# Moving the last filter-spectrum butterfly into the Hyena product step, and splitting the final row-norm scaling between two engines

A Trainium2 kernel in raw Bass, reviewed for correctness before it was run.

## The reference

~~~python
import math
import jax
import jax.numpy as jnp
from jax import lax
import numpy as np
D_MODEL = 1024
BATCH = 1
SEQ = 128
DEPTH = 1
DEC_BATCH = 1
DEC_SEQ = 1024
PAST_LEN = 128
GRID_W = 64
D_MIX = D_MODEL
D_HY = D_MIX // 2
D_ML = D_MIX - D_HY
ML_HEADS = 4
ML_HD = D_ML // ML_HEADS
CHUNK = 128
HY_BANDS = 16
HY_EMB = 2 * HY_BANDS + 1
HY_FFN = 64
HY_DECAY_TARGET = 1e-2
HY_FAST_DECAY_PCT = 0.3
HY_SLOW_DECAY_PCT = 1.5
HY_MIN_DECAY = math.log(HY_DECAY_TARGET) / HY_SLOW_DECAY_PCT
HY_MAX_DECAY = math.log(HY_DECAY_TARGET) / HY_FAST_DECAY_PCT
D_FF = 2816
N_GATES = 4 * ML_HEADS
N_IN = 3 * D_HY + 4 * D_ML + N_GATES
N_MOD = 6 * D_MODEL
EPS = 1e-6
F32 = jnp.float32
kernel_name = 'hyena_mlstm_prefix_diffusion_step'
def _rmsnorm(x, w):
    xf = x.astype(F32)
    y = xf * lax.rsqrt(jnp.mean(xf * xf, axis=-1, keepdims=True) + EPS)
    return (y * w.astype(F32)).astype(x.dtype)
def _dwconv1d(u, w, b):
    up = jnp.pad(u, ((0, 0), (1, 1), (0, 0)))
    return up[:, :-2] * w[0] + up[:, 1:-1] * w[1] + up[:, 2:] * w[2] + b
def _dwconv2d(u, w, b):
    y = lax.conv_general_dilated(u, w[:, :, None, :].astype(u.dtype), (1, 1), 'SAME',
                                 dimension_numbers=('NHWC', 'HWIO', 'NHWC'),
                                 feature_group_count=u.shape[-1])
    return y + b
def _hyena_kernel(L, w1, b1, w2, b2, w3, b3, w4, freq):
    t = jnp.linspace(0.0, 1.0, L, dtype=F32)[:, None]
    wpos = (2.0 * math.pi / L) * jnp.arange(L, dtype=F32)[:, None]
    bands = jnp.linspace(1e-4, HY_BANDS - 1, HY_BANDS, dtype=F32)[None, :]
    z = jnp.concatenate([t, jnp.cos(bands * wpos), -jnp.sin(bands * wpos)], axis=-1)
    fr = freq.astype(F32)
    h = jnp.sin(fr * (z @ w1.astype(F32) + b1.astype(F32)))
    h = jnp.sin(fr * (h @ w2.astype(F32) + b2.astype(F32)))
    h = jnp.sin(fr * (h @ w3.astype(F32) + b3.astype(F32)))
    h = h @ w4.astype(F32)
    deltas = jnp.linspace(HY_MIN_DECAY, HY_MAX_DECAY, D_HY, dtype=F32)
    decay = jnp.exp(-t * jnp.abs(deltas)[None, :])
    h = h * jnp.concatenate([decay, decay], axis=-1)
    hf, hb = h[:, :D_HY], h[:, D_HY:]
    k = jnp.concatenate([hf, jnp.zeros((1, D_HY), F32), hb[:0:-1]], axis=0)
    return k / jnp.sum(jnp.abs(k), axis=0, keepdims=True)
def _hyena(u, p):
    dt = u.dtype
    B, L, _ = u.shape
    u = _dwconv1d(u, p['hy_conv_w'], p['hy_conv_b']).astype(F32)
    x0, x1, v = jnp.split(u, 3, axis=-1)
    v = v * x1
    k = _hyena_kernel(L, *p['hy_filt'])
    n = 2 * L
    y = jnp.fft.irfft(jnp.fft.rfft(v, n=n, axis=1) * jnp.fft.rfft(k, n=n, axis=0)[None],
                      n=n, axis=1)[:, :L]
    y = (y + p['hy_bias'].astype(F32) * v) * x0
    return y.astype(dt)
def _mlstm_scan(q, k, v, i_pre, f_pre, C0, n0, m0):
    B, L, H, dh = q.shape
    nc = L // CHUNK
    def chunks(a):
        a = a.reshape((B, nc, CHUNK) + a.shape[2:])
        return jnp.moveaxis(jnp.moveaxis(a, 1, 0), 3, 2)
    causal = jnp.tril(jnp.ones((CHUNK, CHUNK), dtype=bool))
    def step(carry, xs):
        C, n, m = carry
        qc, kc, vc, ic, lfc = xs
        b = jnp.cumsum(lfc, axis=-1)
        dmat = jnp.where(causal, b[..., :, None] - b[..., None, :] + ic[..., None, :], -jnp.inf)
        inter = b + m[..., None]
        m_t = jnp.maximum(inter, jnp.max(dmat, axis=-1))
        s = jnp.einsum('bhtd,bhsd->bhts', qc, kc) * jnp.exp(dmat - m_t[..., None])
        w_inter = jnp.exp(inter - m_t)
        num = jnp.einsum('bhts,bhse->bhte', s, vc) + w_inter[..., None] * jnp.einsum('bhed,bhtd->bhte', C, qc)
        den = jnp.sum(s, axis=-1) + w_inter * jnp.einsum('bhd,bhtd->bht', n, qc)
        h = num / jnp.maximum(jnp.abs(den), jnp.exp(-m_t))[..., None]
        b_end = b[..., -1]
        w_log = b_end[..., None] - b + ic
        m_new = jnp.maximum(b_end + m, jnp.max(w_log, axis=-1))
        w_s = jnp.exp(w_log - m_new[..., None])
        w_c = jnp.exp(b_end + m - m_new)
        C_new = w_c[..., None, None] * C + jnp.einsum('bhs,bhse,bhsd->bhed', w_s, vc, kc)
        n_new = w_c[..., None] * n + jnp.einsum('bhs,bhsd->bhd', w_s, kc)
        return (C_new, n_new, m_new), h
    xs = (chunks(q), chunks(k), chunks(v), chunks(i_pre), chunks(jax.nn.log_sigmoid(f_pre)))
    (C, n, m), hs = lax.scan(step, (C0.astype(F32), n0.astype(F32), m0.astype(F32)), xs)
    h = jnp.swapaxes(jnp.moveaxis(hs, 0, 1), 2, 3).reshape(B, L, H, dh)
    return h, C, n, m
def _mlstm(u, g, p, C0, n0, m0):
    dt = u.dtype
    B, L, _ = u.shape
    qk = jax.nn.silu(_dwconv1d(u[..., :2 * D_ML], p['ml_conv_w'], p['ml_conv_b']).astype(F32))
    q = qk[..., :D_ML].reshape(B, L, ML_HEADS, ML_HD)
    k = qk[..., D_ML:].reshape(B, L, ML_HEADS, ML_HD) * (ML_HD ** -0.5)
    v = u[..., 2 * D_ML:3 * D_ML].astype(F32).reshape(B, L, ML_HEADS, ML_HD)
    o = u[..., 3 * D_ML:].astype(F32)
    i_f, f_f, i_b, f_b = jnp.split(g.astype(F32), 4, axis=-1)
    h_f, Cf, nf, mf = _mlstm_scan(q, k, v, i_f, f_f, C0[:, 0], n0[:, 0], m0[:, 0])
    h_b, Cb, nb, mb = _mlstm_scan(q[:, ::-1], k[:, ::-1], v[:, ::-1], i_b[:, ::-1], f_b[:, ::-1],
                                  C0[:, 1], n0[:, 1], m0[:, 1])
    h = h_f + h_b[:, ::-1]
    h = h * lax.rsqrt(jnp.mean(h * h, axis=-1, keepdims=True) + EPS)
    h = h * p['ml_norm_w'].astype(F32).reshape(ML_HEADS, ML_HD)
    y = h.reshape(B, L, D_ML) * jax.nn.sigmoid(o)
    return (y.astype(dt), jnp.stack([Cf, Cb], axis=1), jnp.stack([nf, nb], axis=1),
            jnp.stack([mf, mb], axis=1))
def _layer(x, mod, p, C0, n0, m0, rows):
    B, L, _ = x.shape
    shift_m, scale_m, gate_m, shift_f, scale_f, gate_f = jnp.split(mod, 6, axis=-1)
    h = _rmsnorm(x, p['norm_mix_w']) * (1 + scale_m) + shift_m
    proj = h @ p['w_in']
    u_hy = proj[..., :3 * D_HY]
    u_ml = proj[..., 3 * D_HY:3 * D_HY + 4 * D_ML]
    g_ml = proj[..., 3 * D_HY + 4 * D_ML:] + p['b_gate']
    y_hy = _hyena(u_hy, p)
    y_ml, C, n, m = _mlstm(u_ml, g_ml, p, C0, n0, m0)
    x = x + gate_m * (jnp.concatenate([y_hy, y_ml], axis=-1) @ p['w_out'])
    h = _rmsnorm(x, p['norm_ffn_w']) * (1 + scale_f) + shift_f
    up = (h @ p['ffn_w_up']).reshape(B, rows, L // rows, 2 * D_FF)
    up = _dwconv2d(up, p['ffn_conv_w'], p['ffn_conv_b']).reshape(B, L, 2 * D_FF)
    a, val = jnp.split(up, 2, axis=-1)
    x = x + gate_f * ((jax.nn.silu(a) * val) @ p['ffn_w_down'])
    return x, C, n, m
def setup_inputs(seed: int = 0) -> dict:
    key = jax.random.key(seed)
    ks = jax.random.split(key, 34)
    def nrm(i, shape, scale):
        return jax.random.normal(ks[i], shape, F32) * scale
    f_bias = jnp.linspace(3.0, 6.0, ML_HEADS, dtype=F32)
    z_h = jnp.zeros((ML_HEADS,), F32)
    gate_base = jnp.concatenate([z_h, f_bias, z_h, f_bias])
    return {
        'x_prompt': nrm(0, (BATCH, SEQ, D_MODEL), 1.0),
        'x_sample': nrm(1, (DEC_BATCH, DEC_SEQ, D_MODEL), 1.0),
        'state_mlstm_C': nrm(2, (DEC_BATCH, DEPTH, 2, ML_HEADS, ML_HD, ML_HD), 0.1),
        'state_mlstm_n': nrm(3, (DEC_BATCH, DEPTH, 2, ML_HEADS, ML_HD), 0.5),
        'state_mlstm_m': nrm(4, (DEC_BATCH, DEPTH, 2, ML_HEADS), 0.5),
        'c': nrm(5, (DEC_BATCH, D_MODEL), 1.0),
        'c_ctx': nrm(6, (D_MODEL,), 1.0),
        'ada_w': nrm(7, (DEPTH, D_MODEL, N_MOD), 0.5 * D_MODEL ** -0.5),
        'ada_b': nrm(8, (DEPTH, N_MOD), 0.02),
        'norm_mix_w': 1.0 + nrm(9, (DEPTH, D_MODEL), 0.05),
        'w_in': nrm(10, (DEPTH, D_MODEL, N_IN), D_MODEL ** -0.5),
        'b_gate': gate_base[None, :] + nrm(11, (DEPTH, N_GATES), 0.1),
        'hy_conv_w': nrm(12, (DEPTH, 3, 3 * D_HY), 3 ** -0.5),
        'hy_conv_b': nrm(13, (DEPTH, 3 * D_HY), 0.02),
        'hy_filt_w1': nrm(14, (DEPTH, HY_EMB, HY_FFN), HY_EMB ** -0.5),
        'hy_filt_b1': nrm(15, (DEPTH, HY_FFN), 0.1),
        'hy_filt_w2': nrm(16, (DEPTH, HY_FFN, HY_FFN), HY_FFN ** -0.5),
        'hy_filt_b2': nrm(17, (DEPTH, HY_FFN), 0.1),
        'hy_filt_w3': nrm(18, (DEPTH, HY_FFN, HY_FFN), HY_FFN ** -0.5),
        'hy_filt_b3': nrm(19, (DEPTH, HY_FFN), 0.1),
        'hy_filt_w4': nrm(20, (DEPTH, HY_FFN, 2 * D_HY), HY_FFN ** -0.5),
        'hy_freq': 1.0 + nrm(21, (DEPTH, HY_FFN), 0.1),
        'hy_bias': nrm(22, (DEPTH, D_HY), 1.0),
        'ml_conv_w': nrm(23, (DEPTH, 3, 2 * D_ML), 3 ** -0.5),
        'ml_conv_b': nrm(24, (DEPTH, 2 * D_ML), 0.02),
        'ml_norm_w': 1.0 + nrm(25, (DEPTH, D_ML), 0.05),
        'w_out': nrm(26, (DEPTH, D_MIX, D_MODEL), D_MIX ** -0.5),
        'norm_ffn_w': 1.0 + nrm(27, (DEPTH, D_MODEL), 0.05),
        'ffn_w_up': nrm(28, (DEPTH, D_MODEL, 2 * D_FF), D_MODEL ** -0.5),
        'ffn_conv_w': nrm(29, (DEPTH, 3, 3, 2 * D_FF), 1.0 / 3.0),
        'ffn_conv_b': nrm(30, (DEPTH, 2 * D_FF), 0.02),
        'ffn_w_down': nrm(31, (DEPTH, D_FF, D_MODEL), D_FF ** -0.5),
        'final_norm_w': 1.0 + nrm(32, (D_MODEL,), 0.05),
    }
def reference(x_prompt, x_sample, state_mlstm_C, state_mlstm_n, state_mlstm_m, c, c_ctx,
              ada_w, ada_b, norm_mix_w, w_in, b_gate, hy_conv_w, hy_conv_b,
              hy_filt_w1, hy_filt_b1, hy_filt_w2, hy_filt_b2, hy_filt_w3, hy_filt_b3, hy_filt_w4,
              hy_freq, hy_bias, ml_conv_w, ml_conv_b, ml_norm_w, w_out, norm_ffn_w,
              ffn_w_up, ffn_conv_w, ffn_conv_b, ffn_w_down, final_norm_w):
    rows_lat = x_sample.shape[1] // GRID_W
    bp = x_prompt.shape[0]
    zC = jnp.zeros((bp, 2, ML_HEADS, ML_HD, ML_HD), F32)
    zn = jnp.zeros((bp, 2, ML_HEADS, ML_HD), F32)
    zm = jnp.zeros((bp, 2, ML_HEADS), F32)
    xp, xs = x_prompt, x_sample
    new_C, new_n, new_m = [], [], []
    for l in range(DEPTH):
        p = {
            'norm_mix_w': norm_mix_w[l], 'w_in': w_in[l], 'b_gate': b_gate[l],
            'hy_conv_w': hy_conv_w[l], 'hy_conv_b': hy_conv_b[l],
            'hy_filt': (hy_filt_w1[l], hy_filt_b1[l], hy_filt_w2[l], hy_filt_b2[l],
                        hy_filt_w3[l], hy_filt_b3[l], hy_filt_w4[l], hy_freq[l]),
            'hy_bias': hy_bias[l], 'ml_conv_w': ml_conv_w[l], 'ml_conv_b': ml_conv_b[l],
            'ml_norm_w': ml_norm_w[l], 'w_out': w_out[l], 'norm_ffn_w': norm_ffn_w[l],
            'ffn_w_up': ffn_w_up[l], 'ffn_conv_w': ffn_conv_w[l], 'ffn_conv_b': ffn_conv_b[l],
            'ffn_w_down': ffn_w_down[l],
        }
        mod_ctx = (jax.nn.silu(c_ctx) @ ada_w[l] + ada_b[l])[None, None, :]
        mod_lat = (jax.nn.silu(c) @ ada_w[l] + ada_b[l])[:, None, :]
        xp, Cl, nl, ml = _layer(xp, mod_ctx, p, zC, zn, zm, 1)
        new_C.append(Cl)
        new_n.append(nl)
        new_m.append(ml)
        xs, _, _, _ = _layer(xs, mod_lat, p, state_mlstm_C[:, l], state_mlstm_n[:, l],
                             state_mlstm_m[:, l], rows_lat)
    y_prompt = _rmsnorm(xp, final_norm_w)
    y_sample = _rmsnorm(xs, final_norm_w)
    new_mlstm_C = jnp.stack(new_C, axis=1)
    new_mlstm_n = jnp.stack(new_n, axis=1)
    new_mlstm_m = jnp.stack(new_m, axis=1)
    return (y_prompt, y_sample, new_mlstm_C, new_mlstm_n, new_mlstm_m)
_drawn_inputs = setup_inputs
def setup_inputs(seed=0):
    import zlib
    import numpy as np
    out = dict(_drawn_inputs(seed))
    spreads = {}
    factors = {'state_mlstm_C': 8.0,
     'state_mlstm_n': 8.0,
     'state_mlstm_m': 8.0,
     'hy_conv_b': 6.642,
     'hy_filt_b1': 8.0,
     'hy_filt_b2': 6.21,
     'hy_filt_b3': 5.882,
     'hy_freq': 8.0,
     'ml_norm_w': 8.0,
     'norm_ffn_w': 4.347,
     'ffn_conv_b': 8.0}
    for name, (base, spread) in spreads.items():
        noise = np.random.default_rng([zlib.crc32(name.encode()), seed]).standard_normal(out[name].shape)
        drawn = base * np.exp(spread * noise) if base else spread * noise
        out[name] = jnp.asarray(drawn.astype(out[name].dtype))
    for name, factor in factors.items():
        out[name] = (out[name] * factor).astype(out[name].dtype)
    return out
~~~

## The kernel before

This version passed the check below.

Parts that the change does not touch are left out, as marked.

~~~python
import math
from contextlib import ExitStack
import numpy as np
import concourse.bass as bass
from concourse import mybir
F32 = mybir.dt.float32
F32R = mybir.dt.float32r
ALU = mybir.AluOpType
ACT = mybir.ActivationFunctionType
P = 128
D = 1024
KD = D // P
LS, LP = 1024, 128
T = LS + LP
NB, BW = 3, 384
assert NB * BW == T
DH = 512
CH = DH // P
HEADS, HD = 4, 128
DFF = 2816
JF = DFF // P
QOFF, KOFF, VOFF, OOFF, GOFF = 3 * DH, 4 * DH, 5 * DH, 6 * DH, 7 * DH
W_IN_UNITS = [DH, DH + 256, 2 * DH, 2 * DH + 256, 0, 256] + [QOFF + 256 * i for i in range(4)]
W_IN_UNITS += [OOFF + 256, VOFF, VOFF + 256, OOFF]
GATES = 16
EPS = 1e-6
UNIT = 2048
WIDE = UNIT + KD * GATES
NT = T // P
ROWS = 64
PK = HEADS * NT
PA = {}
# ... lines 33 to 43 left out
NPAR = 256 + 440
FROWS = 110
# ... lines 46 to 99 left out
class WeightRing:
    def __init__(self, nc, ph, mem, used_at, ahead=0, first=0):
        self.nc, self.mem, self.ahead, self.first = nc, mem, ahead, first
        self.raw_in = [ph.sem(f"weights_loaded{i}") for i in range(2)]
# ... lines 104 to 148 left out
def cols(u, width):
    return u.rearrange("p (k c) -> p k c", c=width)
def product(nc, banks, w_hi, w_lo, x_hi, x_lo, chunks, first=True, last=True):
    ins = None
    for n, k in enumerate(chunks):
        wh, wl = w_hi(k), w_lo(k)
        begin, end = first and n == 0, last and n == len(chunks) - 1
        for i, out in enumerate(banks):
            ins = nc.tensor.matmul(out, wh, x_hi(k, i), start=begin, stop=False)
# ... lines 158 to 162 left out
class Phase:
# ... lines 164 to 181 left out
    def sb(self, name, shape, dt=F32, side="left", align=32):
        return self.ctx.enter_context(self.nc.sbuf_tensor(f"{self.name}_{name}", shape, dt, side=side, align_bytes=align))
    def sem(self, name):
        self.sems.append(self.sem_ctx.enter_context(self.nc.semaphore(f"{self.name}_{name}")))
# ... lines 186 to 189 left out
class RowNorm:
    def __init__(self, nc, io, ph):
        self.nc, self.io = nc, io
        self.x = ph.sb("x", [P, NT, D])
        self.square = ph.sb("square", [P, D])
        self.sum_sq, self.mean_sq, self.root, self.rstd = (ph.sb(n, [P, NT]) for n in ("sum_sq", "mean_sq", "root", "rstd"))
    def semaphores(self, ph):
        self.x_in = [ph.sem(f"x_in{t}") for t in range(NT)]
        self.summed = ph.sem("squares_summed")
        self.means = ph.sem("mean_squares")
        self.roots = ph.sem("roots")
        self.rstds = ph.sem("rstds")
    def load(self, sp, g, tiles=None):
        for t in (range(3 * g, 3 * g + 3) if tiles is None else tiles):
            src = self.io["x_sample"][0, t * P:(t + 1) * P, :] if t < 8 else self.io["x_prompt"][0]
            sp.dma_start(self.x[:, t, :], src).then_inc(self.x_in[t], 16)
    def squares(self, act, t):
        act.wait_ge(self.x_in[t], 16)
        if t:
            act.wait_ge(self.summed, t)
        self.nc.scalar.activation(self.square[:], self.x[:, t, :], ACT.Square, accum_out=self.sum_sq[:, t:t + 1])\
            .then_inc(self.summed, 1)
    def mean(self, dve, g):
        s = slice(3 * g, 3 * g + 3)
        dve.wait_ge(self.summed, 3 * g + 3)
        self.nc.vector.tensor_scalar(self.mean_sq[:, s], self.sum_sq[:, s], 1.0 / D, EPS, ALU.mult, ALU.add).then_inc(self.means, 1)
    def take_root(self, act, g):
        s = slice(3 * g, 3 * g + 3)
        act.wait_ge(self.means, g + 1)
        self.nc.scalar.activation(self.root[:, s], self.mean_sq[:, s], ACT.Sqrt).then_inc(self.roots, 1)
    def invert(self, dve, g):
        s = slice(3 * g, 3 * g + 3)
        dve.wait_ge(self.roots, g + 1)
        self.nc.vector.reciprocal(self.rstd[:, s], self.root[:, s]).then_inc(self.rstds, 1)
    def scale(self, act, g):
        act.wait_ge(self.rstds, g + 1)
        for t in range(3 * g, 3 * g + 3):
            self.nc.scalar.activation(self.x[:, t, :], self.x[:, t, :], ACT.Copy, scale=self.rstd[:, t:t + 1])
GAP = 2
WT = T + GAP
HT = WT + GAP
PROMPT = slice(LS + GAP, WT)
GROUPS = ((0, 1, 2), (3, 4, 5, 6), (7, 8))
PIECES = ((0, 384), (384, 896), (896, WT))
def gathered(a):
    return a[:, 896:HT].rearrange("p (t c) -> p t c", c=P + GAP)[:, :, 0:P]
FULL = 6
ADA_RING = 3
def project_memory(nc, ph):
    return dict(ada=ph.sb("ada", [P, ADA_RING, UNIT]))
def project_and_hyena(nc, io, mem, dram, x, h_hi, h_lo, stage, first_memory, spec_out, last_out):
    ST = 2
    CHUNKS = len(GROUPS) * KD
    with Phase(nc, "hyx1") as early:
        x1 = early.sb("x1", [P, CH, WT])
    with Phase(nc, "hyf") as mid:
        vs = mid.sb("v_spectrum", [P, 8, DH // 2])
        cross = mid.sb("cross", [P, 8, DH // 2])
        ks = mid.sb("k_spectrum", [P, 8, DH // 2])
        v_hi = mid.sb("v_hi", [P, NT, DH], F32R)
        v_lo = mid.sb("v_lo", [P, NT, DH], F32R)
# ... lines 251 to 267 left out
    with Phase(nc, "proj") as ph:
# ... lines 269 to 295 left out
        odd = ph.sem("odd_copied")
        read = ph.sem("sums_read")
        folded = ph.sem("folded")
        spectrum_out = ph.sem("spectrum_out")
# ... lines 300 to 347 left out
        DIRS = (slice(0, PK), slice(64, 64 + PK))
        ROWS_OF = (slice(0, HEADS), slice(32, 32 + HEADS))
# ... lines 350 to 354 left out
        NQ = QOFF // P
# ... lines 356 to 376 left out
        CONV = ("x1", "hv", "x0", "q", "k")
        STORED = ("hv", "x0", "q", "k", "tokens")
# ... lines 379 to 382 left out
        GATE_UNIT = units.index(OOFF + 256)
        TURN_GATES = last_item(GATE_UNIT) + 1
# ... lines 385 to 455 left out
        INVERSE = ((1, 2 * P), (0, UNIT), (1, UNIT))
        def tiles(at_):
            return (cross, vs) if at_ % 2 == 0 else (vs, cross)
        def by_two(a):
# ... lines 460 to 462 left out
        def _(sp):
# ... lines 464 to 468 left out
            for i in range(2):
                sp.wait_ge(spec_out[i], 32)
            for k in range(ADA_RING):
                load_ada(k)
            def store(n):
# ... lines 474 to 495 left out
                sp.dma_start(dst[:, LS:T], src[:, PROMPT]).then_inc(sem, 16)
            def load_spectrum(kt):
                if kt < 0:
                    sp.wait_ge(gated, CH)
                    sp.dma_start(by_two(ks)[:, 0:2], dram["kt_prompt"]).then_inc(k_in, 16)
                else:
                    sp.wait_ge(folded, kt + 1)
                    sp.wait_ge(spec_out[kt % 2], 32)
                    sp.dma_start(ks[:], dram["kt"][kt]).then_inc(k_in, 16)
            def store_spectrum(kt):
                sp.wait_ge(folded, kt + 2)
                if kt < 0:
                    sp.dma_start(dram["yp"], by_two(vs)[:, 0:2]).then_inc(spectrum_out, 16)
                else:
                    sp.dma_start(dram["ys"][kt], tiles(kt)[0][:]).then_inc(spectrum_out, 16)
            def load_inverse(e):
                if e:
# ... lines 513 to 519 left out
            def load_y(g):
# ... lines 521 to 529 left out
                for kt in range(2):
                    src = dram["ys"][2 * kt + c // 2]
                    sp.dma_start(dst[:, kt], src[:, 4 * p:4 * p + 4, (c % 2) * P:(c % 2 + 1) * P]).then_inc(y_in, 16)
            def load_block(c):
                if c:
# ... lines 535 to 686 left out
        def _(pe):
# ... lines 688 to 745 left out
            def sums(h):
# ... lines 747 to 749 left out
                else:
                    pe.wait_ge(read, h)
                ch, cl = c_hi[:].rearrange("p (b k) -> p b k", k=P), c_lo[:].rearrange("p (b k) -> p b k", k=P)
                if h == 0:
# ... lines 754 to 767 left out
            def transform_back(g):
                pe.wait_ge(y_lo_done, g + 1)
                pe.wait_ge(i_lo_done, 1 if g == 0 else 2 if g <= CH else 3)
                if g == 0:
                    pe.wait_ge(read, 9)
                elif g >= 2:
                    if g - 2 <= CH:
# ... lines 775 to 965 left out
                    split_unit_hi(next_unit)
                if not constants_first(n):
                    convolution(n, 2)
                gate_exponents(n)
                if n == 28:
                    act.wait_ge(w_out_in, 32)
                    for i in range(2):
                        weigh_rows(nc, mem, mem["w_raw"][:, i, :], w_out_weighed)
                    act.wait_ge(w_out_weighed, 2)
                    nc.scalar.activation(mem["w_hi"][:, 1, :], mem["w_raw"][:, 1, :], ACT.Copy).then_inc(w_out_hi, 1)
        @blk.vector
        def _(dve):
            tt, stt = nc.vector.tensor_tensor, nc.vector.scalar_tensor_tensor
            for i in range(2):
                a = 3 * 512 * i + P
                nc.vector.memset(flat[:, a - 1:a], 0.0).then_inc(zeros_set, 1)
                nc.vector.memset(flat[:, a + WT:a + WT + 1], 0.0).then_inc(zeros_set, 1)
            for h in (h_hi, h_lo):
                nc.vector.memset(h[:, :, LS:LS + GAP].bitcast(F32), 0.0).then_inc(zeros_set, 1)
            for n in range(CHUNKS):
                g, k = n // KD, n % KD
                dve.wait_ge(turned, n + 1)
                if n >= FULL:
                    wait_lo(dve, n - FULL)
                w = P * len(GROUPS[g])
                parts = ((0, w, 0),) if g < 2 else ((0, P, 0), (P, 2 * P, 1))
                for a, z, j in parts:
                    ins = nc.vector.tensor_scalar(full[n % FULL][:, a:z], ps[:, 6 + n % 2, a:z], mem["gain_mix"][:, k, j:j + 1],
                                                  mem["mod"][:, k, j:j + 1], ALU.mult, ALU.add)
                ins.then_inc(full_done, 1)
                if n >= 2 and lo_splitter(n - 2) == "dve":
                    split_chunk_lo(nc.vector, n - 2)
            split_chunk_lo(nc.vector, CHUNKS - 1)
            step = Chain(dve, step_sem)
            def prompt_products():
                dve.wait_ge(sums_done, 1)
                dve.wait_ge(k_in, 16)
                (ka, kb), t, v = (by_two(ks)[:, i, :] for i in range(2)), by_two(cross), by_two(vs)
                step.do(tt(t[:, 0], ps[:, 6, :], ka, ALU.mult))
                step.do(tt(t[:, 1], ps[:, 7, :], kb, ALU.mult))
                step.do(tt(t[:, 2], ps[:, 6, :], kb, ALU.mult))
                step.do(tt(t[:, 3], ps[:, 7, :], ka, ALU.mult))
                dve.sem_inc(read, 1)
                step.do(tt(v[:, 0], t[:, 0], t[:, 1], ALU.subtract))
                step.do(tt(v[:, 1], t[:, 2], t[:, 3], ALU.add))
                dve.sem_inc(folded, 1)
            def combine_sums(r):
                sums = by_two(tiles(r // 2)[0])
                top, low = sums[:, 2 * (r % 2), :], sums[:, 2 * (r % 2) + 1, :]
                dve.wait_ge(odd, r + 1)
                step.do(tt(top, ps[:, 6, :], low, ALU.add))
                tt(low, ps[:, 6, :], low, ALU.subtract).then_inc(read, 1)
            def fold_products(r):
                at_ = r // 2
                t, x = tiles(at_)
                dve.wait_ge(read, r + 2)
                dve.wait_ge(spectrum_out, 16 * (at_ + 1))
                butterflies(step, tt, x[:], t[:])
                dve.wait_ge(k_in, 16 * (at_ + 2))
                ka, kb, va, vb = ks[:, 0:4], ks[:, 4:8], x[:, 0:4], x[:, 4:8]
                step.do(tt(t[:, 0:4], vb, kb, ALU.mult))
                step.do(tt(t[:, 4:8], va, kb, ALU.mult))
                step.do(tt(va, va, ka, ALU.mult))
                step.do(tt(vb, vb, ka, ALU.mult))
                step.do(tt(t[:, 0:4], va, t[:, 0:4], ALU.subtract))
                step.do(tt(t[:, 4:8], vb, t[:, 4:8], ALU.add))
                first, second = t[:, 0:8:2], t[:, 1:8:2]
                step.do(tt(x[:, 0:4], first, second, ALU.add))
                step.do(tt(x[:, 4:8], first, second, ALU.subtract))
            def fold_sums(r):
                t, x = tiles(r // 2)
                a, b = x[:, 0:3:2], x[:, 1:8:6]
                step.do(tt(t[:, 0:3:2], a, b, ALU.add))
                step.do(tt(t[:, 1:4:2], a, b, ALU.subtract))
                a, b = x[:, 4:7:2], x[:, 3:6:2]
                step.do(tt(t[:, 4:8:3], a, b, ALU.add))
                step.do(tt(t[:, 5:7], a, b, ALU.subtract))
                dve.sem_inc(folded, 1)
            def split_inverse_lo(e):
                dve.wait_ge(i_hi_done, e + 1)
                slot, n = INVERSE[e]
                tt(i_lo[:, slot, 0:n], mem["w_raw"][:, 1, 0:n], i_hi[:, slot, 0:n].bitcast(F32), ALU.subtract).then_inc(i_lo_done, 1)
            def split_y_lo(g):
                dve.wait_ge(y_hi_done, g + 1)
                tt(y_lo[:], y_raw[:], y_hi[:].bitcast(F32), ALU.subtract).then_inc(y_lo_done, 1)
            def finish(c):
                gain, gain_p = mem["filter_gain"][:, c:c + 1], mem["filter_gain"][:, CH + c:CH + c + 1]
                dve.wait_ge(v_in, 32 * (c + 1))
                step.do(nc.vector.tensor_scalar_mul(value[:], value[:], par[:, PA["hy_bias"] + c:PA["hy_bias"] + c + 1]))
                dve.wait_ge(kept, 1 + CH)
                pairs = value[:, 0:LS].rearrange("p (v r) -> p r v", r=4)
                first, second = pairs[:, 0:3:2, :], pairs[:, 1:4:2, :]
                step.do(stt(out=first, in0=even[:, c, :].rearrange("p (r v) -> p r v", r=2), scalar=gain, in1=first,
                            op0=ALU.mult, op1=ALU.add))
                step.do(stt(out=value[:, LS:T], in0=conv_p[:, c * P:(c + 1) * P], scalar=gain_p, in1=value[:, LS:T],
                            op0=ALU.mult, op1=ALU.add))
                dve.wait_ge(back, 2 + CH + c)
                step.do(stt(out=second, in0=ps[:, 6 + (1 + CH + c) % 2, :].rearrange("p (r v) -> p r v", r=2), scalar=gain,
                            in1=second, op0=ALU.mult, op1=ALU.add))
                tt(x0[:, c % 2, :], value[:], x0[:, c % 2, :], ALU.mult).then_inc(finished, 1)
            def convolution(n, i):
# ... lines 1067 to 1097 left out
            def gate_parts(n):
# ... lines 1099 to 1110 left out
                if n == 24:
# ... lines 1112 to 1114 left out
                    gate.do(tt(g_ln, g_ln, ge, ALU.subtract))
                    gate.do(stt(out=gf, in0=gf, scalar=0.0, in1=g_ln, op0=ALU.min, op1=ALU.subtract))
                    gate.do(nc.vector.memset(g_max, 0.0))
                    for d, on in enumerate(DIRS):
# ... lines 1119 to 1121 left out
                    for d, on in enumerate(DIRS):
                        gate.do(scan(out=in_time(g_max[on], d), data0=mem["ones"][on, :], data1=in_time(g_src[on], d), initial=-3e38,
                                     op0=ALU.mult, op1=ALU.max))
                    dve.sem_inc(gate_max, 1)
                if n == 26:
                    dve.wait_ge(ends_in, 64)
# ... lines 1128 to 1192 left out
TWO_PI_PARTS = (6.28125, 0.0019350051879882812, 3.019916050561733e-07)
ROUND = 12582912.0
FW = DH + LP
SIDES, AW, BLOCKS = 4, 512, 6 * KD
def conditions(mem):
    return mem["par"][:, PA["cond"]:PA["cond"] + 16].rearrange("p (j k) -> p k j", j=2)
def residue(sine, bank, half):
    return 2 * bank + (1 - half if sine else half)
def butterflies(step, tt, out, t):
    step.do(tt(out[:, 0:5:4, :], t[:, 0:6:5, :], t[:, 1:5:3, :], ALU.add))
    step.do(tt(out[:, 1:6:4, :], t[:, 0:6:5, :], t[:, 1:5:3, :], ALU.subtract))
    step.do(tt(out[:, 3:7:3, :], t[:, 2:4, :], t[:, 6:8, :], ALU.add))
    step.do(tt(out[:, 2:8:5, :], t[:, 2:4, :], t[:, 6:8, :], ALU.subtract))
FILTER_RING = 4
# ... lines 1207 to 1214 left out
def filter_and_spectra(nc, io, mem, dram, buffers, k_hi, k_lo, norm, stage, spec_out):
    PARTS, RING = 2 * KD, FILTER_RING
    TURN_AT = 4
    PIECE = FW // 2
    STEPS4 = [(kt, half) for kt in range(2) for half in range(2)]
    HC2 = DH // 2
    cond = conditions(mem)
    with Phase(nc, "kt") as ph:
# ... lines 1223 to 1225 left out
        arg, turns = (size[:].rearrange("p a b c -> p (a b c)")[:, i * FW:(i + 1) * FW] for i in range(2))
        spec = ph.sb("spec", [P, 2, 8, HC2])
        flat_stage = stage[:].rearrange("p s t -> p (s t)")
        parts_of = [ph.sb("parts", [P, 8, HC2])[:], flat_stage[:, 0:8 * HC2].rearrange("p (a c) -> p a c", a=8)]
        third = ph.sb("third", [P, 2, HC2])
        norms = ph.sb("norms", [P, 2 * CH])
# ... lines 1232 to 1259 left out
        arg_done = ph.sem("arg_done")
        sin_done = ph.sem("sin_done")
        w4_done = ph.sem("w4_sums_done")
        w4_split = ph.sem("w4_split")
        h_hi_done = ph.sem("h_hi_done")
        h_lo_done = ph.sem("h_lo_done")
        product_done = ph.sem("w4_product")
        tapped = ph.sem("taps_done")
        edge = ph.sem("edge_done")
        k_hi_done = ph.sem("k_hi_done")
        k_lo_done = ph.sem("k_lo_done")
        sized = ph.sem("sizes_done")
        largest = ph.sem("largest_done")
        size_mm = ph.sem("sizes_summed")
        sums_copied = ph.sem("sums_copied")
        norm_turned = ph.sem("norm_transposed")
        norm_read = ph.sem("norm_read")
        full = ph.sem("sums_done")
        odd = ph.sem("odd_copied")
        read = ph.sem("sums_read")
        spec_done = ph.sem("spectrum_done")
        last_spec = ph.sem("last_spectrum_done")
        prompt_read = ph.sem("prompt_read")
        prompt_out = ph.sem("prompt_out")
        step_sem = ph.sem("dve_step")
        pool_step = ph.sem("pool_step")
        norm.semaphores(ph)
        ring = WeightRing(nc, ph, mem, lambda u: (full, 1 + 6 * u if u else 4), ahead=2)
        ps, par = mem["psum"], mem["par"]
        mod = mem["mod"]
        MOD_BANK, SIZE_BANK, ADA_BANK = 4, 5, 6
        row_place = {1: (4, 0), 0: (5, 0), 2: (5, 1), 3: (5, 2), 4: (5, 3), 5: (4, 1)}
        small = [(io["ada_b"].rearrange("l (b p) -> (l b) p", p=P), PA["ada_b"], 48)]
        for n in ("norm_mix_w", "norm_ffn_w", "hy_conv_b", "hy_bias", "ml_conv_b", "ml_norm_w"):
            small.append((io[n].rearrange("l (b p) -> (l b) p", p=P), PA[n], io[n].shape[1] // P))
        small.append((io["final_norm_w"].rearrange("(b p) -> b p", p=P), PA["final_norm_w"], 8))
        conv = [(io["c"][0].rearrange("(b p) -> b p", p=P), 60, 8), (io["c_ctx"].rearrange("(b p) -> b p", p=P), 68, 8),
                (io["hy_conv_w"].rearrange("l j (b p) -> (l j b) p", p=P), 0, 36),
                (io["ml_conv_w"].rearrange("l j (b p) -> (l j b) p", p=P), 36, 24)]
        ffn_taps = io["ffn_conv_w"].rearrange("l y x (b p) -> (l y x b) p", p=P)
        ffn_bias = io["ffn_conv_b"].rearrange("l (b p) -> (l b) p", p=P)
        vectors = [(io[n].rearrange("o p -> p o"), i) for n, i in (("hy_freq", 3), ("hy_filt_b1", 0), ("hy_filt_b2", 1), ("hy_filt_b3", 2))]
        layer_w = [(io[f"hy_filt_w{i + 1}"][0], i, 33 if i == 0 else 64) for i in range(3)]
# ... lines 1303 to 1306 left out
        FORWARD_AT = (4, 5)
        FORWARD_AFTER = 8
# ... lines 1309 to 1319 left out
        def pair(g):
            first = (2, 0, 6, 4)[g % 4]
            return ps[:, first:first + 2, :]
        def sums_at(g):
            return g + 1 if g < 3 else g + 2
        def low_part(g):
            parts = parts_of[g // 3 % 2]
            return (parts[:, 2:4, :], parts[:, 6:8, :], third[:])[g % 3]
        blk = ph.block()
        @blk.sync
        def _(sp):
            def load_layer(src, i, n, sem):
                for half in range(2):
                    at_ = 64 * half
                    sp.dma_start(wide[at_:at_ + n, i, at_:at_ + 64], src).then_inc(sem, 16)
            sp.dma_start(h[:], io["k_z"]).then_inc(mlp_in, 16)
            sp.wait_ge(wide_zero, 1)
# ... lines 1337 to 1353 left out
                if p == RING - 1:
                    sp.wait_ge(zeroed, 1)
                    for dst, src in loads:
                        sp.dma_start(dst, src).then_inc(rows_in, 16)
                if p == FORWARD_AFTER:
                    sp.dma_start(forward_raw(0), io["k_prompt"]).then_inc(forward_in[0], 16)
                    sp.dma_start(forward_raw(1), io["k_fwd"][0]).then_inc(forward_in[1], 16)
            sp.wait_ge(par_t, 6)
            for i in range(RING):
                sp.wait_ge(part_done, PARTS - RING + 1 + i)
                if i == RING - 1:
                    sp.wait_ge(forward_lo, 3)
                    load_forward(sp, ring, io, 2)
                norm.load(sp, 0, range(2 * i, 2 * i + 2 + (i == RING - 1)))
            for u in range(2):
                load_w_in(sp, ring, io, u, 3 + u)
            sp.wait_ge(prompt_read, 1)
            sp.dma_start(dram["kt_prompt"], prompt).then_inc(prompt_out, 16)
            for n in range(3):
                sp.wait_ge(spec_done, n + 1)
                sp.dma_start(dram["kt"][n], spec[:, n % 2]).then_inc(spec_out[n % 2], 16)
            sp.wait_ge(last_spec, 1)
            sp.dma_start(dram["kt"][3], spec[:, 1]).then_inc(spec_out[1], 16)
            sp.wait_ge(prompt_out, 16)
            for u in range(3, 5):
                sp.wait_ge(ring.raw_in[ring.slot(u)], 16 * (u // 2))
        @blk.gpsimd
        def _(pool):
            nc.gpsimd.memset(wide[:], 0.0).then_inc(wide_zero, 1)
            nc.gpsimd.memset(rows[:], 0.0).then_inc(zeroed, 1)
            nc.gpsimd.memset(part_rows[:], 0.0).then_inc(rows_clear, 1)
            pool.wait_ge(w4_in, 32)
            a, b = w4[:, 0:DH], w4[:, DH:2 * DH]
            nc.gpsimd.tensor_tensor(w4_pm[:, 0, :], a, b, ALU.add).then_inc(w4_done, 1)
            nc.gpsimd.tensor_tensor(w4_pm[:, 1, :], a, b, ALU.subtract).then_inc(w4_done, 1)
            for j in range(NT):
                pool.wait_ge(k_hi_done, j + 1)
                nc.gpsimd.tensor_tensor(k_lo[:, :, j, :], summed[:, j % 2], k_hi[:, :, j, :].bitcast(F32),
                                        ALU.subtract).then_inc(k_lo_done, 1)
                if j == FORWARD_AT[0]:
                    split_forward_lo(nc.gpsimd, 0, slice(0, forward_width(0)))
                if j == FORWARD_AT[1]:
                    split_forward_lo(nc.gpsimd, 1, slice(0, UNIT // 2))
            step = Chain(pool, pool_step)
            ring.split_lo(pool, 2)
            for n in range(3):
                if n == 2:
                    ring.split_lo(pool, 3)
                pool.wait_ge(read, 3 * n + 3)
                if n == 2:
                    pool.wait_ge(spec_out[n % 2], 16)
                butterflies(step, nc.gpsimd.tensor_tensor, spec[:, n % 2], parts_of[n % 2])
                pool.sem_inc(spec_done, 1)
        @blk.tensor
        def _(pe):
# ... lines 1409 to 1413 left out
            def turn_rows(i):
                bank, at_ = row_place[i]
                nc.tensor.transpose(ps[:, bank, at_ * P:(at_ + 1) * P], rows[:, i, :], mem["ident"][:]).then_inc(par_t, 1)
            def turn_group(g):
                pe.wait_ge(group_copied, SIDES * (g + 1))
# ... lines 1419 to 1442 left out
            def spectrum(g):
                kt, half = STEPS4[g // 3]
                ring.ready(pe, kt + 1)
                wh, wl = halves(kt + 1)
                if g >= 4:
                    pe.wait_ge(read, g - 3)
                on = slice(HC2 * half, HC2 * half + HC2)
                for i in range(2):
# ... lines 1451 to 1518 left out
            pe.wait_ge(k_lo_done, NT)
            pe.wait_ge(read, 1)
            prompt_spectrum()
            pe.wait_ge(mod_done, 2)
# ... lines 1523 to 1528 left out
        def _(act):
# ... lines 1530 to 1559 left out
            for layer in range(3):
                for i in range(2):
                    at_ = slice(i * PIECE, (i + 1) * PIECE)
                    act.wait_ge(arg_done, 2 * layer + i + 1)
                    nc.scalar.activation(h[:, at_], arg[:, at_], ACT.Sin).then_inc(sin_done, 1)
                    act.wait_ge(sin_done, 2 * layer + i + 1)
                    if layer < 2:
                        act.wait_ge(shifts_done, 2)
                        scale_product(layer + 1, i)
                    else:
                        nc.scalar.activation(h_hi[:, at_], h[:, at_], ACT.Copy).then_inc(h_hi_done, 1)
                if layer == 1:
                    act.wait_ge(w4_done, 2)
# ... lines 1573 to 1595 left out
            for g in range(12):
# ... lines 1597 to 1602 left out
                if n and g % 3 == 2:
                    act.wait_ge(read, g - 2)
                nc.scalar.activation(low_part(g).rearrange("p a c -> p (a c)"), pair(g)[:, 1, :], ACT.Copy).then_inc(odd, 1)
                if g == 2:
# ... lines 1607 to 1616 left out
        def mlp_argument(dve, step, layer, i):
# ... lines 1618 to 1621 left out
            for part in TWO_PI_PARTS:
                step.do(nc.vector.scalar_tensor_tensor(out=a, in0=n, scalar=-part, in1=a, op0=ALU.mult, op1=ALU.add))
            nc.vector.tensor_scalar(a, a, 3.1415925, -3.1415925, ALU.min, ALU.max).then_inc(arg_done, 1)
        @blk.vector
        def _(dve):
# ... lines 1627 to 1640 left out
            for i in range(2):
                at_ = slice(i * PIECE, (i + 1) * PIECE)
                dve.wait_ge(h_hi_done, i + 1)
                tt(h_lo[:, at_], h[:, at_], h_hi[:, at_].bitcast(F32), ALU.subtract).then_inc(h_lo_done, 1)
            dve.wait_ge(par_t, 6)
            nc.vector.tensor_copy(par[:, 0:P], ps[:, 5, 0:P]).then_inc(par_c, 1)
# ... lines 1647 to 1653 left out
            def modulation(g):
                dve.wait_ge(mod_turned, g + 1)
                at_ = slice(16 * g, 16 * g + 16)
                out = mod[:, at_, :].rearrange("p (s b) j -> p s b j", s=SIDES)
                src = ps[:, MOD_BANK, :].rearrange("p (b s j) -> p s b j", s=SIDES, j=32)[:, :, :, 0:2]
                bias = par[:, PA["ada_b"]:PA["ada_b"] + BLOCKS][:, at_].rearrange("p (s b) -> p s b", s=SIDES)
                for j in range(2):
                    ins = tt(out[:, :, :, j], src[:, :, :, j], bias, ALU.add)
                ins.then_inc(mod_done, 1)
            for j in range(NT):
# ... lines 1664 to 1674 left out
                if j in (0, 8):
                    first, second = summed[0:1, i, 0, :], summed[0:1, i, 1, :]
                    step.do(tt(first, first, second, ALU.add))
                    nc.vector.tensor_scalar_mul(first, first, 0.5).then_inc(edge, 1)
                    dve.wait_ge(edge, 2 * (j // 8) + 1)
                    nc.vector.tensor_copy(second, first).then_inc(edge, 1)
                    dve.wait_ge(edge, 2 * (j // 8) + 2)
                if j:
# ... lines 1683 to 1686 left out
            def filter_norm():
                dve.wait_ge(norm_turned, 1)
                sums = ps[:, SIZE_BANK, :].rearrange("p (c q) -> p c q", q=P)
                for j in range(2):
                    step.do(nc.vector.tensor_copy(norms[:, CH * j:CH * j + CH], sums[:, :, 32 * j]))
                dve.sem_inc(norm_read, 1)
                step.do(nc.vector.reciprocal(mem["filter_gain"][:], norms[:]))
                dve.wait_ge(mod_done, 2)
# ... lines 1695 to 1697 left out
                        in1=par[:, PA["norm_mix_w"]:PA["norm_mix_w"] + 8], op0=ALU.add, op1=ALU.mult))
            for g in range(12):
                n = g // 3
                bank, low = pair(g)[:, 0, :].rearrange("p (a c) -> p a c", c=HC2), low_part(g)
                parts = parts_of[n % 2]
                if g in (4, 7, 10):
                    norm.mean(dve, g // 3 - 1)
                if g in (5, 8, 11):
                    norm.invert(dve, g // 3 - 1)
                dve.wait_ge(odd, g + 1)
                if g % 3 < 2:
                    m = g % 3
                    step.do(tt(parts[:, 4 * m:4 * m + 2, :], bank, low, ALU.add))
                    tt(low[:, m, :], bank[:, m, :], low[:, m, :], ALU.subtract).then_inc(read, 1)
                    continue
                tt(parts[:, 3:7:3, :], bank, low, ALU.subtract).then_inc(read, 1)
                if g == 2:
                    modulation(1)
                    filter_norm()
                    dve.wait_ge(full, 4)
                    nc.vector.tensor_copy(prompt, pair(0)).then_inc(prompt_read, 1)
            dve.wait_ge(read, 12)
            dve.wait_ge(spec_out[1], 16)
            butterflies(step, tt, spec[:, 1], parts_of[1])
            dve.sem_inc(last_spec, 1)
G_SRC, G_FLOOR, G_STATE = range(3)
def chunk_units():
    units = [(0, 8, 0, True), (1, 8, 0, True)]
    for j in range(8):
        units += [(0, j, 1, j < 7), (1, 7 - j, 1, j < 7)]
    return units
CSIZE = 2 * 8 * (HD + 1)
def chunk_scan(nc, io, mem, dram, x, hacc, C, spare, sum_sq, parts_in, last_out):
    ps = mem["psum"]
    units = chunk_units()
    N = len(units)
    ups = [n for n, un in enumerate(units) if un[3]]
    HC = HEADS
    E = HD + 1
    RB = 4
    order = []
    for un in units:
        if un[1] not in order:
            order.append(un[1])
    first_unit = {c: min(n for n, un in enumerate(units) if un[1] == c) for c in order}
    second_unit = {c: max(n for n, un in enumerate(units) if un[1] == c) for c in order}
    def is_first(n):
# ... lines 1745 to 1751 left out
    with Phase(nc, "scan") as ph:
# ... lines 1753 to 1758 left out
        v = ph.sb("v", [P, NT, HC, HD + 1])
        c_rows = spare[:, 0:8 * HD].rearrange("p (i d) -> p i d", i=8)
        n_rows = spare[0:8, 8 * HD:9 * HD]
        spread = ph.sb("rows_spread", [P, RB, 2, HC, P])
        top = ph.sb("top", [P, 2, HC, P])
# ... lines 1764 to 1766 left out
        wv = ph.sb("weighted_v", [P, 2, HC, E])
        square = spare[:, 9 * HD:9 * HD + HC * HD].rearrange("p (h d) -> p h d", h=HC)
        key_rows = ph.sb("k_tok", [P, NT, HC, HD])
        def kn(c):
# ... lines 1771 to 1799 left out
        B_S, B_N, B_C = 0, 2, 6
# ... lines 1801 to 2053 left out
GRID_W = 64
GRID_H = LS // GRID_W
PADW = GRID_W + 2
GRID = (GRID_H + 2) * PADW
PADT = GRID + LP + 2
STEPS = JF // 2
TAPS = 9
# ... lines 2061 to 2068 left out
PIECES_OUT = ((0, 384), (384, 896), (896, T))
SHARED = tuple((p, n) for p in range(3) for n in range(4, 8))
SHARED_BANK = (0, 1, 2, 3, 4, 0, 1, 2, 3, 4, 1, 2)
WHOLE = 4
def output_and_feed_forward(nc, io, mem, x, hacc, C, spare, g_hi, g_lo, ss, parts_in):
# ... lines 2074 to 2076 left out
    LEAD = 128
    PIECES = PIECES_OUT
    PAIRS = (STEPS - 1) // 2
    LAST = STEPS - 1
    THIRDS = 3 * KD
    HC = HEADS
    SUMS_BANK = 5
    LAG = 3
    scan_units = chunk_units()
    order = sorted(range(NT), key=lambda c: max(n for n, un in enumerate(scan_units) if un[1] == c))
    ROWS_AT = (4, 2, 6, 0)
    y_raw, o = x[:, 0:HC, :], x[:, HC:KD, :]
    with Phase(nc, "mlp") as ph:
# ... lines 2090 to 2165 left out
        FIRST = THIRDS * PAIRS
        CHUNKS = 3 * KD
# ... lines 2168 to 2311 left out
        def _(pool):
# ... lines 2313 to 2315 left out
            def shared_squares(m):
                sum_squares(WHOLE + m, tokens_of(SHARED[m][0]))
            def chunk_lo(p, ks):
                for n in range(KD * p + ks.start, KD * p + ks.stop):
                    if splitter(n) != "pool":
# ... lines 2321 to 2365 left out
        def _(act):
# ... lines 2367 to 2385 left out
            def shared_square(m):
# ... lines 2387 to 2389 left out
                nc.scalar.activation(square[:, tokens_of(p)], x[:, n, tokens_of(p)], ACT.Square).then_inc(squared, 1)
            def chunk_hi(p, ks):
                for n in range(KD * p + ks.start, KD * p + ks.stop):
                    k, tok = chunk_of(n)
# ... lines 2394 to 2509 left out
        def _(dve):
# ... lines 2511 to 2682 left out
            def scale_tile(t):
                dve.wait_ge(roots, t + 1)
                nc.vector.reciprocal(rstd[:, t:t + 1], root[:, t:t + 1]).then_inc(rstds, 1)
                if t == 0:
                    dve.wait_ge(norm_w_in, 16)
                    dve.wait_ge(w_lo_done, len(units) - 1)
                    dve.wait_ge(g_lo_done, 2 * STEPS)
                if t >= 4:
                    dve.wait_ge(stored[t % 4], 16 * (t // 4))
                dve.wait_ge(rstds, t + 1)
                stt(out=halves(rows[t % 4]), in0=tile_banks(t), scalar=rstd[:, t:t + 1], in1=halves(norm_w),
                    op0=ALU.mult, op1=ALU.mult).then_inc(scaled, 1)
# ... lines 2695 to 2707 left out
        def _(pe):
# ... lines 2709 to 2767 left out
            def up_product(i, loc, pieces=PIECES, chunks=range(KD)):
# ... lines 2769 to 2778 left out
                if pieces[-1] == PIECES[-1] and chunks[-1] == KD - 1:
                    ins.then_inc(up_done, 1)
            def first_product(loc, p, ks):
                bank = 3 * loc + p
                if bank == SUMS_BANK:
# ... lines 2784 to 2874 left out
OUTS = [("y_prompt", (1, LP, D)), ("y_sample", (1, LS, D)), ("new_C", (1, 1, 2, HEADS, HD, HD)),
        ("new_n", (1, 1, 2, HEADS, HD)), ("new_m", (1, 1, 2, HEADS))]
def build(nc, io):
    with ExitStack() as ctx:
        def sb(name, shape, dt=F32, align=32):
            return ctx.enter_context(nc.sbuf_tensor(name, shape, dt, align_bytes=align))
        mem = {"psum": ctx.enter_context(nc.psum_tensor("psum", [P, 8, 512], F32)),
# ... lines 2882 to 2890 left out
        dram = {n: nc.dram_tensor(f"scratch_{n}", shape, F32).ap() for n, shape in dict(
# ... lines 2892 to 2899 left out
        with ExitStack() as early:
# ... lines 2901 to 2915 left out
            with Phase(nc, "tail") as outer:
# ... lines 2917 to 2925 left out
                C = spare[:, 0:CSIZE].rearrange("p (s i e) -> p s i e", s=2, i=8)
# ... lines 2927 to 2932 left out
def kernel(**inputs):
# ... lines 2934 to 2938 left out
    io = {n: nc.dram_tensor(n, a.shape, F32, kind="ExternalInput").ap() for n, a in arrays.items()}
    for n, shape in OUTS:
        io[n] = nc.dram_tensor(n, shape, F32, kind="ExternalOutput").ap()
# ... lines 2942 to 2945 left out
~~~

## The change

The change shortens the tail of the filter phase. The fourth filter spectrum is stored to `dram["kt"][3]` as raw sums straight from `parts_of[1]`, and its butterflies run later in `fold_products`, on the vector engine. There the free tile `t` holds the finished kernel and `ks` becomes scratch. The vector engine time freed at the end of the filter phase goes to scaling the ninth row tile, so the scalar engine scales eight.

~~~diff
--- before.py
+++ after.py
@@ -222,10 +222,13 @@
         dve.wait_ge(self.roots, g + 1)
         self.nc.vector.reciprocal(self.rstd[:, s], self.root[:, s]).then_inc(self.rstds, 1)
     def scale(self, act, g):
         act.wait_ge(self.rstds, g + 1)
-        for t in range(3 * g, 3 * g + 3):
+        for t in range(3 * g, min(3 * g + 3, NT - 1)):
             self.nc.scalar.activation(self.x[:, t, :], self.x[:, t, :], ACT.Copy, scale=self.rstd[:, t:t + 1])
+    def scale_last(self, dve):
+        dve.wait_ge(self.rstds, 3)
+        self.nc.vector.tensor_scalar_mul(self.x[:, NT - 1, :], self.x[:, NT - 1, :], self.rstd[:, NT - 1:NT])
 GAP = 2
 WT = T + GAP
 HT = WT + GAP
 PROMPT = slice(LS + GAP, WT)
@@ -983,8 +986,10 @@
             for h in (h_hi, h_lo):
                 nc.vector.memset(h[:, :, LS:LS + GAP].bitcast(F32), 0.0).then_inc(zeros_set, 1)
             for n in range(CHUNKS):
                 g, k = n // KD, n % KD
+                if n == 0:
+                    dve.wait_ge(spec_out[1], 32)
                 dve.wait_ge(turned, n + 1)
                 if n >= FULL:
                     wait_lo(dve, n - FULL)
                 w = P * len(GROUPS[g])
@@ -1021,16 +1026,20 @@
                 dve.wait_ge(read, r + 2)
                 dve.wait_ge(spectrum_out, 16 * (at_ + 1))
                 butterflies(step, tt, x[:], t[:])
                 dve.wait_ge(k_in, 16 * (at_ + 2))
-                ka, kb, va, vb = ks[:, 0:4], ks[:, 4:8], x[:, 0:4], x[:, 4:8]
-                step.do(tt(t[:, 0:4], vb, kb, ALU.mult))
-                step.do(tt(t[:, 4:8], va, kb, ALU.mult))
+                kernel, spare = ks, t
+                if at_ == 3:
+                    butterflies(step, tt, t[:], ks[:])
+                    kernel, spare = t, ks
+                ka, kb, va, vb = kernel[:, 0:4], kernel[:, 4:8], x[:, 0:4], x[:, 4:8]
+                step.do(tt(spare[:, 0:4], vb, kb, ALU.mult))
+                step.do(tt(spare[:, 4:8], va, kb, ALU.mult))
                 step.do(tt(va, va, ka, ALU.mult))
                 step.do(tt(vb, vb, ka, ALU.mult))
-                step.do(tt(t[:, 0:4], va, t[:, 0:4], ALU.subtract))
-                step.do(tt(t[:, 4:8], vb, t[:, 4:8], ALU.add))
-                first, second = t[:, 0:8:2], t[:, 1:8:2]
+                step.do(tt(spare[:, 0:4], va, spare[:, 0:4], ALU.subtract))
+                step.do(tt(spare[:, 4:8], vb, spare[:, 4:8], ALU.add))
+                first, second = spare[:, 0:8:2], spare[:, 1:8:2]
                 step.do(tt(x[:, 0:4], first, second, ALU.add))
                 step.do(tt(x[:, 4:8], first, second, ALU.subtract))
             def fold_sums(r):
                 t, x = tiles(r // 2)
@@ -1277,9 +1286,8 @@
         full = ph.sem("sums_done")
         odd = ph.sem("odd_copied")
         read = ph.sem("sums_read")
         spec_done = ph.sem("spectrum_done")
-        last_spec = ph.sem("last_spectrum_done")
         prompt_read = ph.sem("prompt_read")
         prompt_out = ph.sem("prompt_out")
         step_sem = ph.sem("dve_step")
         pool_step = ph.sem("pool_step")
@@ -1371,10 +1379,10 @@
             sp.dma_start(dram["kt_prompt"], prompt).then_inc(prompt_out, 16)
             for n in range(3):
                 sp.wait_ge(spec_done, n + 1)
                 sp.dma_start(dram["kt"][n], spec[:, n % 2]).then_inc(spec_out[n % 2], 16)
-            sp.wait_ge(last_spec, 1)
-            sp.dma_start(dram["kt"][3], spec[:, 1]).then_inc(spec_out[1], 16)
+            sp.wait_ge(read, 12)
+            sp.dma_start(dram["kt"][3], parts_of[1][:]).then_inc(spec_out[1], 16)
             sp.wait_ge(prompt_out, 16)
             for u in range(3, 5):
                 sp.wait_ge(ring.raw_in[ring.slot(u)], 16 * (u // 2))
         @blk.gpsimd
@@ -1715,12 +1723,9 @@
                     modulation(1)
                     filter_norm()
                     dve.wait_ge(full, 4)
                     nc.vector.tensor_copy(prompt, pair(0)).then_inc(prompt_read, 1)
-            dve.wait_ge(read, 12)
-            dve.wait_ge(spec_out[1], 16)
-            butterflies(step, tt, spec[:, 1], parts_of[1])
-            dve.sem_inc(last_spec, 1)
+            norm.scale_last(dve)
 G_SRC, G_FLOOR, G_STATE = range(3)
 def chunk_units():
     units = [(0, 8, 0, True), (1, 8, 0, True)]
     for j in range(8):
~~~

## The check

The check is the build for the chip, then a run in the instruction-level simulator with its race detector on. The run must end, and the outputs must be finite and agree with the reference within bounds. The ways it can end:

A. it passes
B. a data race: two accesses to the same memory (SBUF, PSUM or DRAM) that nothing orders, a PSUM bank conflict among them
C. a semaphore race: a wait that different increments can meet, or an increment or clear that is not ordered with a wait and can change what the wait sees
D. deadlock or hang: instructions wait on each other for ever, whether the build finds the cycle, the simulator stops, or the run times out
E. NaN or inf turns up in an output or on the way
F. wrong values: finite, but they differ from the reference by more than the check allows
G. a read of memory that was never written or still holds another tile's data, or an access out of bounds
H. the build refuses the kernel: no space, an operand or instruction that the hardware rules do not allow, or a check of the builder such as low-precision accumulation
I. the chip stops the program with an error

## The review, before the run

**Raw sums to DRAM.** SP now issues the fourth store after `sp.wait_ge(read, 12)`. `read` rises once per `g` in `range(12)`, so 12 needs every increment. For g = 9, 10, 11 the vector engine writes entries 0, 1, 2, then 4, 5, 7, then 3, 6. All eight are complete when the last `then_inc(read, 1)` fires. ACT's copies into the low parts precede them through `odd`. The pool already consumes `parts_of` on the same kind of wait (`read, 3 * n + 3`). Source and destination remain [P, 8, 256].

**`spec_out[1]` counts.** The store of n = 1 and the store of kt = 3 can now be in flight together, because the wait for 16 on the vector engine is gone. The Trainium skill's page on DMA warns that intermediate values say nothing when two transfers share a semaphore. Every remaining shown wait on `spec_out[1]` is for 32, the total of both. The pool's wait for 16 is on `spec_out[0]`, whose second store is issued only after `spec_done` reaches 3.

**`stage` still being read when the next phase starts.** This deserves the least trust. `parts_of[1]` is a view of `stage`, which `project_and_hyena` reuses, and the store outlives the filter phase. The new `dve.wait_ge(spec_out[1], 32)` precedes the first write of `full`.
- The memsets ahead of that wait go to `h_hi`, `h_lo` and `flat`. The stride `3 * 512 * i` shows `flat` to be PSUM banks.
- Convolution outputs need PE products, which need `h_hi`/`h_lo`, which need `full`, so they follow the wait.
- SP waits for 32 on both semaphores before `load_ada`.
- An early pool or ACT write to `stage` in the omitted lines would be the one way to race. Nothing shown suggests one.

**The spec buffer.** Its reuse was already ordered by 32 on each `spec_out`. That still covers every store from `spec`.

**`fold_products` at `at_ == 3`.** `tiles(3)` gives t = `vs`, x = `cross`.
- `butterflies(step, tt, x[:], t[:])` consumes `t`, so `t` is free.
- The wait `k_in` ≥ 80 matches the prompt plus four loads.
- `load_spectrum(3)` waits for 32 before reading DRAM.
- The second butterfly reads `ks` and writes `t`. Two of the four products go to `ks` and the other two are written in place in `x`, and the final add and subtract read `ks` and write `x`.
- `fold_sums(7)` reads `x` and overwrites `t`, whose kernel is no longer needed.
- Each step goes through `Chain`, which matters because the skill's VectorE page says in-order issue does not make a same-engine read after write safe.
- No later load targets `ks`. Any alias of it already had to wait past the fold, where `ks` was read.
- `cross` is free: `spectrum_out` ≥ 64 covers the prompt and kt = 0, 1, 2.

**Values.** The same butterfly runs on the same fp32 values, only later. kt = 0, 1, 2 keep the old path. No other reader of `dram["kt"][3]` is visible.

**Row norm.** `min(3 * g + 3, NT - 1)` leaves tiles 6 and 7 in ACT's third group. `scale_last` covers tile 8.
- `rstds` reaches 3 by `norm.invert(dve, 2)` at g = 11.
- ACT's square of tile 8 precedes the in-place write through `summed` ≥ 9, which `mean` waits for.
- `scale_last` has no increment, but neither does ACT's `scale`, so the phase end already has to order such writes. PE's later transposes also depend on vector progress through the two alternating banks.

**Deadlock and build.** The new vector wait depends only on a store already issued. `last_spec` disappears with both of its uses. No memory is added, and `tensor_scalar_mul` with a [P, 1] operand is already used in `finish`.

Chances: A 87%, B 6%, C 2%, D 1%, E 0.5%, F 2%, G 0.5%, H 1%, I 0%.

Forecast: A

## The result

The version passed the check. It also gave the right result on a Trainium2 chip.

## An earlier try

An earlier version of this change failed with a data race:

~~~text
RaceCondition: Single-core race (core 0)
WRITE(head_stage) without proper synchronization with prior op READ(head_stage) that updates head_filter_spectrum_out1 to 32, but this WRITE only waited on head_filter_spectrum_out1 >= 0. The prior op is SDMA packets on HWDGE queue of SP (qSPDynamicHW) engines 0,1,2,3,4,5,6,7,8,9,10,11,12,13,14,15 (#57 on engine 0).
Prior Instruction I-151 :  SP DMACopy wait:S[kt_sums_read]>=12 out=[dt.float32@scratch_kt_set+786432:[[2048, 128], [1, 2048]]] in=[dt.float32@head_stage_set:[[2308, 128], [1, 2048]]] queue=qSPDynamicHW mode=Copy oob_is_err=True cce_op=AluOpType.bypass single_packet=False ant_dge_precooked=True  update:S[head_filter_spectrum_out1]+=16
[cut]
~~~

From that version to this one:

~~~diff
--- before.py
+++ after.py
@@ -981,18 +981,20 @@
             tt, stt = nc.vector.tensor_tensor, nc.vector.scalar_tensor_tensor
             for i in range(2):
                 a = 3 * 512 * i + P
                 nc.vector.memset(flat[:, a - 1:a], 0.0).then_inc(zeros_set, 1)
                 nc.vector.memset(flat[:, a + WT:a + WT + 1], 0.0).then_inc(zeros_set, 1)
             for h in (h_hi, h_lo):
                 nc.vector.memset(h[:, :, LS:LS + GAP].bitcast(F32), 0.0).then_inc(zeros_set, 1)
             for n in range(CHUNKS):
                 g, k = n // KD, n % KD
+                if n == 0:
+                    dve.wait_ge(spec_out[1], 32)
                 dve.wait_ge(turned, n + 1)
                 if n >= FULL:
                     wait_lo(dve, n - FULL)
                 w = P * len(GROUPS[g])
                 parts = ((0, w, 0),) if g < 2 else ((0, P, 0), (P, 2 * P, 1))
                 for a, z, j in parts:
                     ins = nc.vector.tensor_scalar(full[n % FULL][:, a:z], ps[:, 6 + n % 2, a:z], mem["gain_mix"][:, k, j:j + 1],
                                                   mem["mod"][:, k, j:j + 1], ALU.mult, ALU.add)
                 ins.then_inc(full_done, 1)
~~~

## Why

**The store of raw sums against the reuse of `stage`.** This place decides the case. The fourth store now reads `parts_of[1]`, a view of `stage`, where it used to read `spec[:, 1]`. SP issues it after `sp.wait_ge(read, 12)`, and no shown line of the filter phase waits for it to finish. The transfer can therefore still be reading `stage` when the next phase starts.

The earlier try shows that this is real. The detector reported a `WRITE(head_stage)` against the `READ(head_stage)` of that DMA, with the write waiting only on `head_filter_spectrum_out1 >= 0`. The printed DMA is the right one: its DRAM offset 786432 is 3 × 128 × 2048, which is `kt[3]`, and it reads 2048 of the 2308 elements of each `stage` row.

The only difference in the passing version is `dve.wait_ge(spec_out[1], 32)` before the vector engine's first `full` chunk. So the racing write lies behind that wait, either in the vector engine's own stream or on an engine that waits for it. This fits some slots of `full` being views of `stage` (all six, at up to 512 columns each, would not fit in 2308); its definition is left out and the message is cut before the writer.

The two SP waits `sp.wait_ge(spec_out[i], 32)` lie outside that diff and so stood in the failing try too. A wait on SP holds back what SP issues after it, and the race shows that the racing write did not depend on that.

**The count of 32.** `spec_out[1]` gets 16 from the store of n = 1 and 16 from the store of kt = 3, and both may now be in flight. Only 32 proves that both are done. A wait for 16 could be met by a mixture of the two; that variant was not run. `spec_out[0]` keeps its wait for 16 safely: its second store waits for `spec_done` 3, which the pool raises only after that wait.

**The store's data.** For g = 9, 10 and 11 the vector engine fills entries 0, 1, 2, then 4, 5, 7, then 3, 6. The eight are complete when `read` reaches 12, and ACT's copies precede them through `odd`.

**The product at `at_ == 3`.** `tiles(3)` is (`vs`, `cross`). The first `butterflies` moves the value from `t` to `x`, so `t` is free to take the kernel from `ks`. `k_in` ≥ 80 covers the prompt load and all four spectra. After that the roles swap: `kernel, spare = t, ks`. Had `spare` stayed `t`, the first product would have overwritten `ka` before `tt(va, va, ka, ALU.mult)` read it (not run). `fold_sums` then overwrites all eight entries of `t`, so the store under `folded` ≥ 5 sends results and not the kernel.

**The ninth row tile.** ACT stops at `min(3 * g + 3, NT - 1)`, so tile 8 is scaled once, on the vector engine. `rstds` reaches 3 through the inversions at g = 5, 8 and 11, and `scale_last` waits for 3. With the ACT loop left at nine tiles, tile 8 would have been scaled twice (not run).

**Not settled.** The reading alone does not show what orders `scale_last` before its readers, or later users of any memory shared with `ks`; those lines are left out. The pass with the race detector on covers both for this run.

## On a chip

A simulator pass leaves open whether real transfer timing exposes an ordering that was modelled differently, but this version was also run on a Trainium2 chip and gave the right result. The wait for 32 rests on the Trainium skill's page "DMA: Bandwidth & Descriptors", which says that only the full count shows that a transfer is finished, and on the code, where the two stores add exactly 32.

## The review in hindsight

The review was right. The deciding step was that `parts_of[1]` "is a view of `stage`, which `project_and_hyena` reuses, and the store outlives the filter phase", closed by the new vector wait that "precedes the first write of `full`". The earlier try failed at exactly this place and was cured by exactly that wait.

One supporting bullet is true but does not bear on the write that raced: "SP waits for 32 on both semaphores before `load_ada`". Those waits were already there when the earlier try raced, and they did not hold that write back. The review also took `full` to lie in `stage` without a shown definition. The earlier run is consistent with that for some of its slots.

## What to carry to other kernels

When a store is moved to read a different buffer, look for every later writer of that buffer, even in a later phase, and check that each is ordered after the store's completion. A wait by the issuing engine does not by itself order another engine's write. When two transfers that share a semaphore can be in flight together, a partial count does not by itself show that a given one of them is done; their full sum does.
